# Reordered tail pipeline: expert add-back, third normalisation, u3 transposes and the per-layer-embedding gate matmuls across ScalarE, VectorE and TensorE

A Trainium2 kernel in raw Bass, reviewed for correctness before it was run.

## The reference

~~~python
import math
import jax, jax.numpy as jnp
from jax import lax
import numpy as np
D_MODEL = 1024
BATCH = 1
SEQ = 512
DEPTH = 1
D_LRU = 1024
LRU_HEADS = 16
LRU_HEAD_DIM = D_LRU // LRU_HEADS
CONV_WIDTH = 4
LRU_C = 8.0
D_POOL = 512
POOL_WINDOWS = (2, 4, 8, 16)
POOL_GROUPS = len(POOL_WINDOWS)
POOL_GROUP_DIM = D_POOL // POOL_GROUPS
D_IN = 2 * D_LRU + D_POOL + 2 * D_MODEL
N_GROUPS = 4
EXPERTS_PER_GROUP = 8
N_EXPERTS = N_GROUPS * EXPERTS_PER_GROUP
TOP_K_EXPERT = 2
D_EXPERT = 512
EXPERT_BLOCK = 256
PLE_DIM = 256
EPS = 1e-6
kernel_name = "hybrid_rglru_pool_hmoe_ple"
def rms_norm(x, g):
    xf = x.astype(jnp.float32)
    y = xf * lax.rsqrt(jnp.mean(xf * xf, axis=-1, keepdims=True) + EPS)
    return (y * g.astype(jnp.float32)).astype(x.dtype)
def causal_depthwise_conv(x, w, b):
    c = x.shape[-1]
    y = lax.conv_general_dilated(x, w[:, None, :].astype(x.dtype), window_strides=(1,),
                                 padding=[(CONV_WIDTH - 1, 0)],
                                 dimension_numbers=('NWC', 'WIO', 'NWC'),
                                 feature_group_count=c)
    return y + b.astype(x.dtype)
def _lin_rec_combine(c1, c2):
    a1, b1 = c1
    a2, b2 = c2
    return a1 * a2, a2 * b1 + b2
def rg_lru(x, w_r, b_r, w_i, b_i, lam):
    bsz, s, _ = x.shape
    xf = x.astype(jnp.float32)
    xh = xf.reshape(bsz, s, LRU_HEADS, LRU_HEAD_DIM)
    r = jax.nn.sigmoid(jnp.einsum('bshi,hij->bshj', xh, w_r.astype(jnp.float32)).reshape(bsz, s, D_LRU) + b_r.astype(jnp.float32))
    i = jax.nn.sigmoid(jnp.einsum('bshi,hij->bshj', xh, w_i.astype(jnp.float32)).reshape(bsz, s, D_LRU) + b_i.astype(jnp.float32))
    log_a = -LRU_C * r * jax.nn.softplus(-lam.astype(jnp.float32))
    a = jnp.exp(log_a)
    mult = jnp.sqrt(-jnp.expm1(2.0 * log_a))
    u = mult * (i * xf)
    _, h = lax.associative_scan(_lin_rec_combine, (a, u), axis=1)
    return h.astype(x.dtype)
def multiscale_pool(x, w_pool, scale):
    bsz, s, _ = x.shape
    xg = x.astype(jnp.float32).reshape(bsz, s, POOL_GROUPS, POOL_GROUP_DIM)
    csum = jnp.cumsum(xg, axis=1)
    pos = jnp.arange(s, dtype=jnp.float32)
    outs = []
    for g, w in enumerate(POOL_WINDOWS):
        c = csum[:, :, g]
        shifted = jnp.pad(c, ((0, 0), (w, 0), (0, 0)))[:, :s]
        count = jnp.minimum(pos + 1.0, float(w))[None, :, None]
        outs.append((c - shifted) / count - xg[:, :, g])
    pooled = jnp.stack(outs, axis=2)
    mixed = jnp.einsum('bsgc,gcd->bsgd', pooled, w_pool.astype(jnp.float32)).reshape(bsz, s, D_POOL)
    return (mixed * scale.astype(jnp.float32)).astype(x.dtype)
def hierarchical_moe(u, w_rg, b_rg, w_re, b_re, w_gate_e, w_up_e, w_down_e):
    n, d = u.shape
    uf = u.astype(jnp.float32)
    group_logits = uf @ w_rg.astype(jnp.float32) + b_rg.astype(jnp.float32)
    g_idx = jnp.argmax(group_logits, axis=-1)
    p_group = jnp.take_along_axis(jax.nn.softmax(group_logits, axis=-1), g_idx[:, None], axis=-1)
    exp_logits = (uf @ w_re.astype(jnp.float32) + b_re.astype(jnp.float32)).reshape(n, N_GROUPS, EXPERTS_PER_GROUP)
    sel = jnp.take_along_axis(exp_logits, g_idx[:, None, None], axis=1)[:, 0]
    top_v, top_i = lax.top_k(sel, TOP_K_EXPERT)
    gates = p_group * jax.nn.softmax(top_v, axis=-1)
    expert_ids = g_idx[:, None].astype(jnp.int32) * EXPERTS_PER_GROUP + top_i.astype(jnp.int32)
    a_tot = n * TOP_K_EXPERT
    flat_e = expert_ids.reshape(-1)
    flat_tok = jnp.repeat(jnp.arange(n, dtype=jnp.int32), TOP_K_EXPERT)
    flat_w = gates.reshape(-1)
    order = jnp.argsort(flat_e)
    e_s = flat_e[order]
    tok_s = flat_tok[order]
    w_s = flat_w[order]
    counts = jnp.bincount(flat_e, length=N_EXPERTS)
    padded = ((counts + EXPERT_BLOCK - 1) // EXPERT_BLOCK) * EXPERT_BLOCK
    pad_end = jnp.cumsum(padded)
    pad_start = pad_end - padded
    start = jnp.cumsum(counts) - counts
    dest = pad_start[e_s] + (jnp.arange(a_tot, dtype=jnp.int32) - start[e_s])
    num_blocks = (a_tot + N_EXPERTS * (EXPERT_BLOCK - 1) + EXPERT_BLOCK - 1) // EXPERT_BLOCK
    rows = num_blocks * EXPERT_BLOCK
    row_tok = jnp.full((rows,), n, dtype=jnp.int32).at[dest].set(tok_s)
    u_pad = jnp.concatenate([u, jnp.zeros((1, d), u.dtype)], axis=0)
    xb = u_pad[row_tok].reshape(num_blocks, EXPERT_BLOCK, d)
    block_expert = jnp.minimum(
        jnp.searchsorted(pad_end, jnp.arange(num_blocks, dtype=jnp.int32) * EXPERT_BLOCK, side='right'),
        N_EXPERTS - 1)
    def expert_block(args):
        xblk, e = args
        h = jax.nn.silu(xblk @ w_gate_e[e]) * (xblk @ w_up_e[e])
        return h @ w_down_e[e]
    y = lax.map(expert_block, (xb, block_expert)).reshape(rows, d)
    contrib = y[dest] * w_s[:, None].astype(y.dtype)
    return jax.ops.segment_sum(contrib, tok_s, num_segments=n)
def setup_inputs(seed: int = 0) -> dict:
    key = jax.random.key(seed)
    ks = jax.random.split(key, 32)
    L, D = DEPTH, D_MODEL
    nrm = lambda k, shape, scale: jax.random.normal(k, shape, jnp.float32) * scale
    a_lo, a_hi = 0.9 ** (1.0 / LRU_C), 0.999 ** (1.0 / LRU_C)
    a0 = jax.random.uniform(ks[9], (L, D_LRU), jnp.float32, a_lo, a_hi)
    return {
        "x": nrm(ks[0], (BATCH, SEQ, D), 1.0),
        "p": nrm(ks[1], (DEPTH, BATCH, SEQ, PLE_DIM), 1.0),
        "norm_mix_g": 1.0 + nrm(ks[2], (L, D), 0.05),
        "w_in": nrm(ks[3], (L, D, D_IN), D ** -0.5),
        "conv_w": nrm(ks[4], (L, CONV_WIDTH, D_LRU), CONV_WIDTH ** -0.5),
        "conv_b": nrm(ks[5], (L, D_LRU), 0.02),
        "w_rg": nrm(ks[6], (L, LRU_HEADS, LRU_HEAD_DIM, LRU_HEAD_DIM), LRU_HEAD_DIM ** -0.5),
        "b_rg": nrm(ks[7], (L, D_LRU), 0.02),
        "w_ig": nrm(ks[8], (L, LRU_HEADS, LRU_HEAD_DIM, LRU_HEAD_DIM), LRU_HEAD_DIM ** -0.5),
        "b_ig": nrm(ks[10], (L, D_LRU), 0.02),
        "lru_lambda": jnp.log(a0) - jnp.log1p(-a0),
        "w_pool": nrm(ks[11], (L, POOL_GROUPS, POOL_GROUP_DIM, POOL_GROUP_DIM), POOL_GROUP_DIM ** -0.5),
        "pool_scale": 1.0 + nrm(ks[12], (L, D_POOL), 0.05),
        "w_up_a": nrm(ks[13], (L, D_LRU, D), D_LRU ** -0.5),
        "w_up_b": nrm(ks[14], (L, D_POOL, D), D_POOL ** -0.5),
        "w_out": nrm(ks[15], (L, D, D), D ** -0.5),
        "norm_ffn_g": 1.0 + nrm(ks[16], (L, D), 0.05),
        "w_router_group": nrm(ks[17], (L, D, N_GROUPS), D ** -0.5),
        "b_router_group": nrm(ks[18], (L, N_GROUPS), 0.01),
        "w_router_expert": nrm(ks[19], (L, D, N_EXPERTS), D ** -0.5),
        "b_router_expert": nrm(ks[20], (L, N_EXPERTS), 0.01),
        "w_gate_e": nrm(ks[21], (L, N_EXPERTS, D, D_EXPERT), D ** -0.5),
        "w_up_e": nrm(ks[22], (L, N_EXPERTS, D, D_EXPERT), D ** -0.5),
        "w_down_e": nrm(ks[23], (L, N_EXPERTS, D_EXPERT, D), D_EXPERT ** -0.5),
        "norm_ple_g": 1.0 + nrm(ks[24], (L, D), 0.05),
        "w_ple": nrm(ks[25], (L, PLE_DIM, D), PLE_DIM ** -0.5),
        "w_ple_gate": nrm(ks[26], (L, D, D), D ** -0.5),
        "final_norm_g": 1.0 + nrm(ks[27], (D,), 0.05),
    }
def reference(x, p, norm_mix_g, w_in, conv_w, conv_b, w_rg, b_rg, w_ig, b_ig, lru_lambda,
              w_pool, pool_scale, w_up_a, w_up_b, w_out, norm_ffn_g,
              w_router_group, b_router_group, w_router_expert, b_router_expert,
              w_gate_e, w_up_e, w_down_e, norm_ple_g, w_ple, w_ple_gate, final_norm_g):
    bsz, s, d = x.shape
    h = x
    for l in range(DEPTH):
        u = rms_norm(h, norm_mix_g[l])
        z = u @ w_in[l]
        xa = z[..., :D_LRU]
        ya = z[..., D_LRU:2 * D_LRU]
        xb = z[..., 2 * D_LRU:2 * D_LRU + D_POOL]
        gate_logits = z[..., 2 * D_LRU + D_POOL:]
        xa = causal_depthwise_conv(xa, conv_w[l], conv_b[l])
        ha = rg_lru(xa, w_rg[l], b_rg[l], w_ig[l], b_ig[l], lru_lambda[l]) * jax.nn.gelu(ya)
        hb = multiscale_pool(xb, w_pool[l], pool_scale[l])
        gates = jax.nn.sigmoid(gate_logits.astype(jnp.float32)).astype(h.dtype)
        merged = gates[..., :d] * (ha @ w_up_a[l]) + gates[..., d:] * (hb @ w_up_b[l])
        h = h + merged @ w_out[l]
        u = rms_norm(h, norm_ffn_g[l])
        moe_out = hierarchical_moe(u.reshape(bsz * s, d), w_router_group[l], b_router_group[l],
                                   w_router_expert[l], b_router_expert[l],
                                   w_gate_e[l], w_up_e[l], w_down_e[l])
        h = h + moe_out.reshape(bsz, s, d)
        u = rms_norm(h, norm_ple_g[l])
        ple_gate = jax.nn.sigmoid((u @ w_ple_gate[l]).astype(jnp.float32)).astype(h.dtype)
        h = h + ple_gate * (p[l] @ w_ple[l])
    return rms_norm(h, final_norm_g)
_drawn_inputs = setup_inputs
def setup_inputs(seed=0):
    import zlib
    import numpy as np
    out = dict(_drawn_inputs(seed))
    spreads = {}
    factors = {'b_rg': 23.68,
     'b_ig': 17.827,
     'b_router_group': 3.137,
     'b_router_expert': 3.835,
     'norm_ple_g': 6.846}
    for name, (base, spread) in spreads.items():
        noise = np.random.default_rng([zlib.crc32(name.encode()), seed]).standard_normal(out[name].shape)
        drawn = base * np.exp(spread * noise) if base else spread * noise
        out[name] = __import__('jax').numpy.asarray(drawn.astype(out[name].dtype))
    for name, factor in factors.items():
        out[name] = (out[name] * factor).astype(out[name].dtype)
    return out
~~~

## The kernel before

This version passed the check below.

Parts that the change does not touch are left out, as marked.

~~~python
from contextlib import ExitStack
import concourse.bass as bass
from concourse import mybir
ALU = mybir.AluOpType
ACT = mybir.ActivationFunctionType
AX = mybir.AxisListType
F32 = mybir.dt.float32
F32R = mybir.dt.float32r
BF16 = mybir.dt.bfloat16
I32 = mybir.dt.int32
U32 = mybir.dt.uint32
P = 128
EPS = 1e-6
LRU_C = 8.0
WINDOWS = (2, 4, 8, 16)
GELU_CUBIC = 0.044715
GELU_SCALE = 1.5957691216057308
SLOTS = 8
SLOT = 4096
C = 64
UNROLL = 8
BIG = 1e30
def build(nc, x, p, norm_mix_g, w_in, conv_w, conv_b, w_rg, b_rg, w_ig, b_ig, lru_lambda, w_pool, pool_scale,
          w_up_a, w_up_b, w_out, norm_ffn_g, w_router_group, b_router_group, w_router_expert, b_router_expert,
          w_gate_e, w_up_e, w_down_e, norm_ple_g, w_ple, w_ple_gate, final_norm_g, out):
    _, S, D = x.shape
    TT = S // P
    KD = D // P
    NX = conv_w.shape[2] // P
    NB = w_up_b.shape[1] // P
    NG = b_router_group.shape[1]
    NE = b_router_expert.shape[1]
    PG = NE // NG
    FE = w_gate_e.shape[3]
    KF = FE // P
    KP = p.shape[3] // P
    NL = NG + NE
    HALF = D // 2
    FAR = 4096
# ... lines 40 to 44 left out
    FIRST_MERGE = 5
    FIRST_OUT = len(blocks) - 2
# ... lines 47 to 55 left out
    y_rows = nc.dram_tensor("expert_rows", [2 * S, D], F32, kind="Internal").ap()
    y_halves = y_rows.rearrange("r (h d) -> (r h) d", h=2)
    ctx = ExitStack()
    with ctx:
        def sb(name, shape, dt=F32):
            return ctx.enter_context(nc.sbuf_tensor(name, shape, dt))
        def sem(name):
            return ctx.enter_context(nc.semaphore(name))
# ... lines 64 to 68 left out
        PAD = WINDOWS[-1]
        W = PAD + S
# ... lines 71 to 77 left out
        junk = sb("junk", [P, D])
        h1 = r1[:, :].rearrange("p (i d) -> p i d", i=TT)
        xin = r2[:, :].rearrange("p (i d) -> p i d", i=TT)
        ha = r2[:, :].rearrange("p (c t) -> p c t", c=NX)
        u2 = r2[:, :].rearrange("p (i d) -> p i d", i=TT)
        merged = r3[:, :].rearrange("p (k t) -> p k t", k=KD)
        u2T = ring[:, 7, :].rearrange("p (k t) -> p k t", k=KD)
        diag = r3[:, 0:NX * 2 * P].rearrange("p (c w j) -> p c w j", c=NX, w=2)
        wpool = r3[:, NX * 2 * P:NX * 2 * P + NB * P].rearrange("p (g j) -> p g j", g=NB)
# ... lines 87 to 95 left out
        wsum = r3[:, o:o + 2 * W].rearrange("p (b t) -> p b t", b=2)
        uT_high = r1_r[:, :].rearrange("p (k t) -> p k t", k=KD)
        uT_low = slot_r[0][:, :].rearrange("p (k t) -> p k t", k=KD)
        ha_high = slot_r[7][:, :].rearrange("p (c t) -> p c t", c=NX)
        ha_low = r2_r[:, :].rearrange("p (c t) -> p c t", c=NX)
        hb_high = r4_r[:, :].rearrange("p (g t) -> p g t", g=NB)[:, :, PAD:W]
        hb_low = slot_r[6][:, SLOT - NB * S:SLOT].rearrange("p (g t) -> p g t", g=NB)
        merged_high = slot_r[5][:, :].rearrange("p (k t) -> p k t", k=KD)
        merged_low = r3_r[:, :].rearrange("p (k t) -> p k t", k=KD)
        def block_half(slot, h):
            return slot.rearrange("p (k f) -> p k f", k=KD)[:, 4 * h:4 * h + 4, :]
        def high_half(n, h):
            return block_half(slot_r[1 + 2 * (n % 2)][:, :], h)
# ... lines 109 to 116 left out
        yrow = r4[:, 0:4 * HALF].rearrange("p (b d) -> p b d", b=4)
        xT = junk[:, :].rearrange("p (b k c) -> p b k c", b=2, k=KD)
        o = 0
        def r3_part(n):
# ... lines 121 to 130 left out
        NV = 8 * NX + NB
# ... lines 132 to 146 left out
        rstd = sb("rstd", [P, 4 * TT])
        wrt = sb("wrt", [P, KD, NL])
        brt = sb("brt", [P, NL])
        lg = sb("lg", [P, TT, NL])
# ... lines 151 to 165 left out
        bank = [ctx.enter_context(nc.psum_tensor(f"bank{b}", [P, 512], F32)) for b in range(8)]
# ... lines 167 to 251 left out
        row_free = sem("row_free")
        y_in = [[sem(f"y_in{k}_{i}") for i in range(TT)] for k in range(2)]
        pT_psum = sem("pT_psum")
        pT_ready = sem("pT_ready")
        ple_psum = sem("ple_psum")
        ple_ready = sem("ple_ready")
        h2_ready = sem("h2_ready")
        pg_high_ready = sem("pg_high_ready")
        pg_low_ready = [sem(f"pg_low_ready{step}") for step in range(3)]
# ... lines 261 to 270 left out
        def split_high(act, n, h):
            act.wait_ge(half_in[n % 2][h], 16 * sum(1 for m, g in halves if m <= n and m % 2 == n % 2 and g == h))
            nc.scalar.activation(high_half(n, h), whole_half(n, h), ACT.Copy).then_inc(high_ready, 1)
        def split_low(eng, api, n, h):
            eng.wait_ge(high_ready, halves.index((n, h)) + 1)
            api.tensor_tensor(low_half(n, h), whole_half(n, h), high_half(n, h),
                              ALU.subtract).then_inc(low_ready[low_engine[n, h]], 1)
        gate_steps = ((0, slice(0, KD)), (1, slice(0, KD // 2)), (1, slice(KD // 2, KD)))
        def gate_low(eng, api, step):
            h, ks = gate_steps[step]
            eng.wait_ge(pg_high_ready, step + 1)
# ... lines 282 to 288 left out
        T_PLE = 0
        T_PG = T_PLE + 1
# ... lines 291 to 293 left out
        pT = ring[:, s0, KP * D + TT * KP * P:KP * D + 2 * TT * KP * P].rearrange("p (k t) -> p k t", k=KP)
        y_back = ring[:, 5:7, :].rearrange("p s (i k d) -> p (s i) k d", i=2, k=2)
        ple = ring[:, 7, :].rearrange("p (i d) -> p i d", i=TT)
        u3 = u2
        u3T_high = slot_r[0][:, :].rearrange("p (k t) -> p k t", k=KD)
        u3T_low = merged_low
        psig = r4[:, 0:2 * HALF].rearrange("p (b d) -> p b d", b=2)
        final_gain = r4[:, 2 * HALF:4 * HALF]
        def ple_bank(q):
            return bank[(0, 1, 2, 3, 6, 7)[q % 6]]
        def gate_part(kind, h):
            of = {"whole": ring[:, T_PG + h, :], "low": slot_r[T_PG + h][:, :], "high": slot_r[T_PG + 2 + h][:, :]}[kind]
            return of.rearrange("p (k f) -> p k f", k=KD)
        block = ctx.enter_context(nc.Block())
        @block.sync
        def _(sp):
# ... lines 310 to 330 left out
            for n, h in halves:
# ... lines 332 to 339 left out
                if (n, h) == (FIRST_OUT, 1):
                    for i in range(TT):
                        sp.dma_start(h1[:, i, :], x[0, i * P:(i + 1) * P, :]).then_inc(x_back[i], 16)
            def load_expert(m, e):
                n, k, w = m, (KD, KD, KF)[m % 3], (w_gate_e, w_up_e, w_down_e)[m % 3]
                src = w[0, e].rearrange("(k p) n -> p k n", p=P) if isinstance(e, int) else \
                    w[0, bass.ds(e, 1)].rearrange("o (k p) n -> p (o k) n", p=P)
                sp.dma_start(wslot(n, k), src).then_inc(slot_full[n % SLOTS], 16)
# ... lines 348 to 357 left out
            with sp.Fori(0, rounds) as r:
                with sp.Fori(0, NE // UNROLL) as g:
# ... lines 360 to 372 left out
                    with sp.Else():
# ... lines 374 to 376 left out
                        wait_expert_read(3 * UNROLL + 1)
                        sp.dma_start(wslot(T_PG, KD), wg[:, :, 0:HALF]).then_inc(slot_full[T_PG], 16)
            sp.wait_ge(row_free, rounds * NE + 4)
            for i in range(TT):
                for k in range(2):
                    sp.dma_start(y_back[:, i, k, :], y_rows[k * S + i * P:k * S + (i + 1) * P, :]).then_inc(y_in[k][i], 16)
            sp.dma_start(wslot(T_PG + 1, KD), wg[:, :, HALF:D]).then_inc(slot_full[T_PG + 1], 16)
            sp.dma_start(final_gain, final_norm_g.partition_broadcast(P)).then_inc(final_gain_in, 16)
            for q in range(2 * TT):
                i, part = q // 2, slice((q % 2) * HALF, (q % 2 + 1) * HALF)
                sp.wait_ge(final_ready, q + 1)
                sp.dma_start(out[0, i * P:(i + 1) * P, part], u3[:, i, part]).then_inc(stored, 16)
            sp.wait_ge(stored, 16 * 2 * TT)
        @block.gpsimd
        def _(pool):
# ... lines 392 to 454 left out
            with pool.Fori(0, rounds) as r:
                with pool.Fori(0, NE // UNROLL) as g:
# ... lines 457 to 466 left out
                    for m in (UNROLL - 2, UNROLL - 1):
                        release_row(n0, m)
            gate_low(pool, nc.gpsimd, 0)
            gate_low(pool, nc.gpsimd, 2)
        @block.scalar
        def _(act):
# ... lines 473 to 479 left out
            def norm(q, src):
                after(nc.scalar.activation(junk[:, :], src, ACT.Square, accum_out=ssq[:, q:q + 1]))
                nc.scalar.activation(std[:, q:q + 1], ssq[:, q:q + 1], ACT.Sqrt, bias=eps[:, 0:1],
                                     scale=1.0 / D).then_inc(std_done, 1)
            def copy_transposed(q, dst, banks):
                i, h = q // 2, q % 2
                act.wait_ge(ut_psum, q + 1)
# ... lines 487 to 491 left out
            for i in range(TT):
# ... lines 493 to 496 left out
                if i >= 1:
                    copy_transposed(2 * i - 2, uT_high, (4, 5, 6, 7))
                    copy_transposed(2 * i - 1, uT_high, (4, 5, 6, 7))
            copy_transposed(2 * TT - 2, uT_high, (4, 5, 6, 7))
            copy_transposed(2 * TT - 1, uT_high, (4, 5, 6, 7))
            split_high(act, 0, 1)
            for h in range(2):
# ... lines 504 to 546 left out
            def merge_gate(kind, j):
                t = position[kind, j]
                act.wait_ge(tile_done, t + 1)
                if kind == "gb":
                    nc.scalar.activation(merged[:, j, :], bank[t % 4][:, :], ACT.Sigmoid).then_inc(gate_b_ready, 1)
                else:
                    if j >= 4:
                        act.wait_ge(merged_sum, j - 3)
# ... lines 555 to 558 left out
            for t, (kind, c) in enumerate(tiles):
                n = t // 4
                if n >= 1 and (n + 1, t % 4) in halves:
                    split_high(act, n + 1, t % 4)
                if n == FIRST_MERGE and t % 4 < 2:
                    for d in range(2):
                        pool_scaled(2 * (t % 4) + d)
# ... lines 566 to 576 left out
                if kind == "ua":
                    merged_split(c)
                if t >= 2 and tiles[t - 2][0] == "xa":
                    lru_gates(tiles[t - 2][1])
            act.dma_start(gain[:, :], norm_ffn_g[0].partition_broadcast(P)).then_inc(gain_in, 16)
            for i in range(TT):
                act.wait_ge(h1_ready, TT + i + 1)
                norm(TT + i, h1[:, i, :])
                if i >= 1:
                    copy_transposed(2 * (TT + i - 1), u2T, (4, 5, 6, 7))
                    copy_transposed(2 * (TT + i - 1) + 1, u2T, (4, 5, 6, 7))
            def copy_logits(part):
                act.wait_ge(lgT_psum, part + 1)
# ... lines 590 to 592 left out
            copy_logits(0)
            copy_transposed(4 * TT - 2, u2T, (4, 5, 6, 7))
            copy_transposed(4 * TT - 1, u2T, (4, 5, 6, 7))
            copy_logits(1)
            act.wait_ge(gdiff_ready, 1)
# ... lines 598 to 606 left out
                nc.scalar.activation(xrow, bank[0][:, :], ACT.Copy).then_inc(xrow_ready, 1)
            def copy_xT(b, n):
                act.wait_ge(xT_psum, n)
                nc.scalar.activation(xT[:, b, :, :].rearrange("p (h j) c -> p j h c", h=2),
                                     bank[4][:, :].rearrange("p (j h c) -> p j h c", j=4, h=2), ACT.Copy).then_inc(xT_ready, 1)
            copy_rows(1)
            copy_xT(0, 1)
            with act.Fori(0, rounds) as r:
                with act.Fori(0, NE // UNROLL) as g:
                    n0 = act.snap((r * (NE // UNROLL) + g) * UNROLL)
                    for m in range(UNROLL):
                        b = m % 2
                        act.wait_ge(gate_up_psum, n0 + (m + 1))
                        nc.scalar.activation(sig, bank[2][:, 0:FE // 2], ACT.Sigmoid).then_inc(sig_ready, 1)
                        copy_rows(n0 + (m + 2))
                        copy_xT(1 - b, n0 + (m + 2))
            last = act.snap(rounds * (16 * 3 * NE // SLOTS))
            def gate_high(step):
                h, ks = gate_steps[step]
                act.wait_ge(slot_full[T_PG + h], last + slots_at(T_PG + h))
                nc.scalar.activation(gate_part("high", h)[:, ks, :], gate_part("whole", h)[:, ks, :],
                                     ACT.Copy).then_inc(pg_high_ready, 1)
            def copy_ple(q):
                act.wait_ge(ple_psum, q + 1)
                nc.scalar.activation(ple[:, q // 2, (q % 2) * HALF:(q % 2 + 1) * HALF], ple_bank(q)[:, :],
                                     ACT.Copy).then_inc(ple_ready, 1)
            gate_high(0)
            after(nc.scalar.activation(std[:, 2 * TT:2 * TT + 1], eps[:, :], ACT.Sqrt))
            for q in range(4):
                copy_ple(q)
            for i in range(TT):
                act.wait_ge(h2_ready, i + 1)
                norm(2 * TT + i, h1[:, i, :])
                if i < 2:
                    copy_ple(4 + 2 * i)
                    copy_ple(5 + 2 * i)
                if i >= 1:
                    copy_transposed(2 * (2 * TT + i - 1), u3T_high, (4, 5, 6, 7))
                    copy_transposed(2 * (2 * TT + i - 1) + 1, u3T_high, (4, 5, 6, 7))
                if i >= 2:
                    gate_high(i - 1)
            copy_transposed(6 * TT - 2, u3T_high, (4, 5, 6, 7))
            copy_transposed(6 * TT - 1, u3T_high, (4, 5, 6, 7))
            for q in range(2 * TT):
                act.wait_ge(pg_psum, q + 1)
                if q >= 2:
                    act.wait_ge(h3_ready, q - 1)
                nc.scalar.activation(psig[:, q % 2, :], bank[q % 4][:, :], ACT.Sigmoid).then_inc(pg_sig, 1)
                if q >= TT:
                    after(nc.scalar.activation(std[:, 2 * TT + q:2 * TT + q + 1], eps[:, :], ACT.Sqrt))
                    act.wait_ge(h3_ready, q + 1)
                    norm(2 * TT + q, h1[:, q - TT, :])
        @block.vector
        def _(dve):
            v = nc.vector
            steps = 0
            def after(ins):
                nonlocal steps
                steps += 1
                ins.then_inc(dve_chain, 1)
                dve.wait_ge(dve_chain, steps)
            def normalise(q, src, dst):
                dve.wait_ge(std_done, q + 1)
                after(v.reciprocal(rstd[:, q:q + 1], std[:, q:q + 1]))
                v.scalar_tensor_tensor(out=dst, in0=src, scalar=rstd[:, q:q + 1], in1=gain[:, :], op0=ALU.mult,
                                       op1=ALU.mult).then_inc(norm_done, 1)
            def uT_split(q, high=uT_high, low=uT_low):
                i, h = q // 2 % TT, q % 2
                dve.wait_ge(ut_ready, q + 1)
                part = slice(4 * h, 4 * h + 4), slice(i * P, (i + 1) * P)
                v.tensor_tensor(low[:, part[0], part[1]], bank[4 + q % 4][:, :].rearrange("p (k t) -> p k t", k=4),
                                high[:, part[0], part[1]], ALU.subtract).then_inc(ut_low, 1)
            dve.wait_ge(gain_in, 16)
            for i in range(TT):
                normalise(i, xin[:, i, :], xin[:, i, :])
                if i >= 1:
                    uT_split(2 * i - 2)
                    uT_split(2 * i - 1)
            uT_split(2 * TT - 2)
            uT_split(2 * TT - 1)
            dve.wait_ge(const_ready, 8)
            dve.wait_ge(vec_psum, 1)
# ... lines 689 to 710 left out
            def conv(c):
# ... lines 712 to 714 left out
                for d in (1, 2, 3):
                    ins = v.scalar_tensor_tensor(out=y[:, d:S], in0=z[:, 0:S - d], scalar=tap(3 - d, c), in1=y[:, d:S],
                                                 op0=ALU.mult, op1=ALU.add)
                    if d < 3:
                        after(ins)
                    else:
                        ins.then_inc(conv_done, 1)
            def lru(c):
# ... lines 723 to 753 left out
            def merge_up(kind, j):
                t = position[kind, j]
                dve.wait_ge(tile_done, t + 1)
                if kind == "ub":
                    dve.wait_ge(gate_b_ready, j + 1)
                    v.tensor_tensor(merged[:, j, :], merged[:, j, :], bank[t % 4][:, :], ALU.mult).then_inc(up_b_used, 1)
                else:
                    dve.wait_ge(gate_a_ready, j + 1)
                    v.tensor_tensor(gate_a(j), gate_a(j), bank[t % 4][:, :], ALU.mult).then_inc(up_a_used, 1)
# ... lines 763 to 768 left out
            def residual(q):
                t, h, i = position["out", q], q // TT, q % TT
                dve.wait_ge(tile_done, t + 1)
                dve.wait_ge(x_back[i], 16)
                res = h1[:, i, h * HALF:(h + 1) * HALF]
                v.tensor_tensor(res, res, bank[t % 4][:, :], ALU.add).then_inc(h1_ready, 1)
            for t, (kind, c) in enumerate(tiles):
# ... lines 776 to 778 left out
                if kind == "xa":
                    conv(c)
                if t >= 2 and tiles[t - 2][0] == "xa":
                    lru(tiles[t - 2][1])
                if n == FIRST_MERGE and t % 4 < 2:
                    for d in range(2):
                        pool_split(2 * (t % 4) + d)
# ... lines 786 to 788 left out
                if kind in ("ua", "ub"):
                    merge_up(kind, c)
                if t >= 1 and tiles[t - 1][0] == "ua":
                    merged_split(tiles[t - 1][1])
                if kind == "out":
# ... lines 794 to 796 left out
                    if c >= TT:
                        normalise(c, h1[:, c - TT, :], u2[:, c - TT, :])
                if low_engine.get((n + 1, t % 4)) == "vector":
                    split_low(dve, v, n + 1, t % 4)
# ... lines 801 to 806 left out
            def first_max(scores, n, best, index, cands, onehot):
                after(v.tensor_reduce(best, scores, AX.X, ALU.max))
                after(v.tensor_tensor(cands, scores, bc(best, n), ALU.is_equal))
                after(v.scalar_tensor_tensor(out=cands, in0=cands, scalar=-float(C),
                                             in1=iota[:, 0:n].unsqueeze(1).to_broadcast([P, TT, n]),
                                             op0=ALU.mult, op1=ALU.add))
                after(v.tensor_reduce(index, cands, AX.X, ALU.min))
                after(v.tensor_tensor(onehot, cands, bc(index, n), ALU.is_equal))
            def make_pick(b, e):
                where = place[:, e, :] if isinstance(e, int) else place[:, bass.ds(e, 1), :].rearrange("p o i -> p (o i)")
                v.tensor_tensor(pick[:, b, :, :], iota[:, :].unsqueeze(1).to_broadcast([P, TT, C]), bc(where, C),
                                ALU.is_equal).then_inc(pick_ready, 1)
# ... lines 819 to 826 left out
            after(v.tensor_tensor(el_g, lg[:, :, NG:NL].rearrange("p i (g e) -> p i g e", g=NG),
                                  g4[:, 1, :, :].unsqueeze(3).to_broadcast([P, TT, NG, PG]), ALU.min))
            first_max(el[:, :, :], NE, t4[:, 2, :], t4[:, 3, :], cand[:, :, :], oh1[:, :, :])
            after(v.scalar_tensor_tensor(out=el[:, :, :], in0=oh1[:, :, :], scalar=-2 * BIG, in1=el[:, :, :],
# ... lines 831 to 859 left out
            def make_info(b, e):
                src = info[:, e, :, :] if isinstance(e, int) else \
                    info[:, bass.ds(e, 1), :, :].rearrange("p o i c -> p (o i) c")
                v.tensor_copy(pinfo[:, b, :, :], src).then_inc(pick_ready, 1)
            def take_info(at):
                v.tensor_scalar(row_i[:, at:at + 1], bank[1][:, 0:1], row_base[:, 0:1], None, ALU.add).then_inc(info_ready, 1)
                v.tensor_copy(gate_c[:, at:at + 1], bank[1][:, 1:2]).then_inc(info_ready, 1)
            make_info(0, 0)
            dve.wait_ge(rounds_ready, 1)
            dve.wait_ge(info_psum, 1)
            take_info(0)
            dve.sem_inc(y_stored, 1)
            rounds = dve.value_load(rounds_i[0:1, 0:1], min_val=1, max_val=S // C)
            with dve.Fori(0, rounds) as r:
                with dve.Fori(0, NE // UNROLL) as g:
                    n0 = dve.snap((r * (NE // UNROLL) + g) * UNROLL)
                    for m in range(UNROLL):
                        b = m % 2
                        nxt = g * UNROLL + (m + 1)
                        make_pick(1 - b, nxt)
                        make_info(1 - b, nxt)
                        dve.wait_ge(sig_ready, n0 + (m + 1))
                        v.tensor_tensor(hid, sig, bank[2][:, 0:FE // 2], ALU.mult).then_inc(gated, 1)
                        dve.wait_ge(gated, n0 + (m + 1))
                        v.tensor_tensor(hid, hid, bank[2][:, FE // 2:FE], ALU.mult).then_inc(hidden_ready, 1)
                        dve.wait_ge(hT_psum, n0 + (m + 1))
                        v.tensor_copy(hT.rearrange("p (h j) c -> p j h c", h=2),
                                      bank[3][:, 0:FE // 2].rearrange("p (j h c) -> p j h c", j=2, h=2)).then_inc(hT_ready, 1)
                        dve.wait_ge(info_psum, n0 + (m + 2))
                        take_info((m + 1) % UNROLL)
                        dve.wait_ge(y_psum, n0 + (m + 1))
                        dve.wait_ge(row_free, n0 + (m + 1))
                        v.tensor_scalar(yrow[:, m % 4, :], bank[5][:, :], gate_c[:, m:m + 1], None,
                                        ALU.mult).then_inc(y_stored, 1)
                dve.wait_ge(pick_ready, r * (2 * NE) + 2 * (NE + 1))
                v.tensor_scalar(place[:, :, :], place[:, :, :], -float(C), None, ALU.add).then_inc(next_round, 1)
                dve.wait_ge(next_round, r + 1)
            dve.wait_ge(pT_psum, 1)
            for k in range(KP):
                v.tensor_copy(pT[:, k, :], bank[4 + k][:, :]).then_inc(pT_ready, 1)
            def add_experts(i):
                for k in range(2):
                    dve.wait_ge(y_in[k][i], 16)
                    ins = v.tensor_tensor(h1[:, i, :], h1[:, i, :], y_back[:, i, k, :], ALU.add)
                    if k == 0:
                        after(ins)
                    else:
                        ins.then_inc(h2_ready, 1)
            add_experts(0)
            dve.wait_ge(gain_in, 48)
            for i in range(TT):
                if i + 1 < TT:
                    add_experts(i + 1)
                normalise(2 * TT + i, h1[:, i, :], u3[:, i, :])
                if i >= 1:
                    uT_split(2 * (2 * TT + i - 1), u3T_high, u3T_low)
                    uT_split(2 * (2 * TT + i - 1) + 1, u3T_high, u3T_low)
                if i == 2:
                    gate_low(dve, v, 1)
            uT_split(6 * TT - 2, u3T_high, u3T_low)
            uT_split(6 * TT - 1, u3T_high, u3T_low)
            dve.wait_ge(h2_ready, TT)
            dve.wait_ge(ple_ready, 2 * TT)
            dve.wait_ge(final_gain_in, 16)
            for q in range(2 * TT):
                h, i = q // TT, q % TT
                cols = slice(h * HALF, (h + 1) * HALF)
                dve.wait_ge(pg_sig, q + 1)
                after(v.tensor_tensor(psig[:, q % 2, :], psig[:, q % 2, :], ple[:, i, cols], ALU.mult))
                v.tensor_tensor(h1[:, i, cols], h1[:, i, cols], psig[:, q % 2, :], ALU.add).then_inc(h3_ready, 1)
                if h == 1:
                    dve.wait_ge(h3_ready, q + 1)
                    for g in range(2):
                        part = slice(g * HALF, (g + 1) * HALF)
                        if g == 0:
                            dve.wait_ge(std_done, 3 * TT + i + 1)
                            after(v.reciprocal(rstd[:, 3 * TT + i:3 * TT + i + 1], std[:, 3 * TT + i:3 * TT + i + 1]))
                        v.scalar_tensor_tensor(out=u3[:, i, part], in0=h1[:, i, part],
                                               scalar=rstd[:, 3 * TT + i:3 * TT + i + 1], in1=final_gain[:, part],
                                               op0=ALU.mult, op1=ALU.mult).then_inc(final_ready, 1)
        @block.tensor
        def _(pe):
            def mm(*a, **k):
                return nc.tensor.matmul(*a, **k)
            pe.wait_ge(const_ready, 2)
            def transpose_rows(q, src, banks):
                i, h = q // 2, q % 2
                if h == 0:
                    pe.wait_ge(norm_done, i + 1)
                if q % (2 * TT) >= 4:
                    norm_ = q // (2 * TT)
                    pe.wait_ge(*((ut_low, q - 3), (ut_ready, q - 3), (ut_low, q - 2 * TT - 3))[norm_])
                for k in range(4):
                    ins = nc.tensor.transpose(bank[banks[q % 4]][:, k * P:(k + 1) * P],
                                              src[:, i % TT, (4 * h + k) * P:(4 * h + k + 1) * P], ident[:, :])
                ins.then_inc(ut_psum, 1)
            for q in range(2 * TT):
# ... lines 957 to 976 left out
            for t, (kind, c) in enumerate(tiles):
# ... lines 978 to 989 left out
                for g in range(k_tiles // 4):
                    for part in ("high", "low"):
                        for k in range(4 * g, 4 * g + 4):
                            if t % 4 == 0 and k % 4 == 0:
                                if part == "high":
                                    pe.wait_ge(high_ready, halves.index((n, g)) + 1)
                                else:
                                    pe.wait_ge(*lows_at(n, g))
                            if (kind, c, part) == ("out", 0, "high"):
                                pe.wait_ge(merged_low_ready, k + 1)
                            w = (high_half if part == "high" else low_half)(n, g)[:, k % 4, :]
                            for factor, x_ in enumerate(moving[kind][0:2 if part == "high" else 1]):
                                flags = dict(start=(k == 0 and part == "high" and factor == 0),
                                             stop=(k == k_tiles - 1 and part == "low"))
                                if kind == "out":
                                    ins = mm(dst, x_[:, k, (c % TT) * P:(c % TT + 1) * P], w, **flags)
                                else:
                                    ins = mm(dst, w[:, (t % 4) * P:(t % 4 + 1) * P], x_[:, k, :], **flags)
                ins.then_inc(tile_done, 1)
                if kind == "out" and c > TT:
                    transpose_rows(2 * (c - 1), u2, (4, 5, 6, 7))
                    transpose_rows(2 * (c - 1) + 1, u2, (4, 5, 6, 7))
                if t >= 2 and tiles[t - 2][0] == "xa":
                    lru_gates(tiles[t - 2][1])
                if t // 4 == FIRST_MERGE - 1 and t % 4 >= 2:
                    mix(2 * (t % 4) - 4)
                    mix(2 * (t % 4) - 3)
            pe.wait_ge(h1_ready, 2 * TT)
            def logits(part):
                for k in range(KD):
                    at = 64 * (k % 2)
                    ins = mm(bank[0][at:at + NL, logit_parts[part]], wrt[:, k, :], u2T[:, k, logit_parts[part]],
                             start=(k < 2), stop=(k >= KD - 2))
                ins.then_inc(lgT_psum, 1)
            def logits_by_token(i):
# ... lines 1025 to 1073 left out
            with pe.Fori(0, rounds) as r:
                with pe.Fori(0, NE // UNROLL) as g:
# ... lines 1076 to 1078 left out
                    for m in range(UNROLL):
                        b = m % 2
                        pe.wait_ge(xT_ready, n0 + (m + 1))
                        for which in range(2):
                            n = 3 * m + which
                            pe.wait_ge(slot_full[n % SLOTS], laps + slots_at(n))
                            w = wslot(n, KD)
                            for k in range(KD):
                                for h in range(2):
                                    ins = mm(bank[2][h * C:(h + 1) * C, which * (FE // 2):(which + 1) * (FE // 2)],
                                             xT[:, b, k, :], w[:, k, h * (FE // 2):(h + 1) * (FE // 2)],
                                             start=(k == 0), stop=(k == KD - 1))
                            ins.then_inc(gate_up_psum if which else gate_psum, 1)
                        pe.wait_ge(pick_ready, n0 * 2 + 2 * (m + 2))
                        gather(1 - b)
                        pe.wait_ge(hidden_ready, n0 + (m + 1))
                        for j in range(2):
                            ins = nc.tensor.transpose(bank[3][:, j * P:(j + 1) * P], hid[:, j * P:(j + 1) * P], ident[:, :])
                        ins.then_inc(hT_psum, 1)
                        pe.wait_ge(info_ready, n0 * 2 + 2 * (m + 1))
                        gather_info(1 - b)
                        pe.wait_ge(xrow_ready, n0 + (m + 2))
                        transpose_x()
                        n = 3 * m + 2
                        pe.wait_ge(slot_full[n % SLOTS], laps + slots_at(n))
                        pe.wait_ge(y_stored, n0 + (m + 1))
                        pe.wait_ge(hT_ready, n0 + (m + 1))
                        w = wslot(n, KF)
                        for k in range(KF):
                            for h in range(2):
                                ins = mm(bank[5][h * C:(h + 1) * C, :], hT[:, k, :], w[:, k, h * HALF:(h + 1) * HALF],
                                         start=(k == 0), stop=(k == KF - 1))
                        ins.then_inc(y_psum, 1)
            last = pe.snap(rounds * (16 * 3 * NE // SLOTS))
            pe.wait_ge(y_stored, rounds * NE + 1)
            pe.wait_ge(xT_ready, rounds * NE + 1)
            pe.wait_ge(info_ready, rounds * (2 * NE) + 2)
            pe.wait_ge(slot_full[s0], last + slots_at(T_PLE) + 16)
            for i in range(TT):
                for k in range(KP):
                    ins = nc.tensor.transpose(bank[4 + k][:, i * P:(i + 1) * P], p_rows[:, i, k * P:(k + 1) * P], ident[:, :])
            ins.then_inc(pT_psum, 1)
            pe.wait_ge(pT_ready, KP)
            for i in range(TT):
                for h in range(2):
                    q = 2 * i + h
                    if q >= 6:
                        pe.wait_ge(ple_ready, q - 5)
                    for k in range(KP):
                        ins = mm(ple_bank(q)[:, :], pT[:, k, i * P:(i + 1) * P], wple[:, k, h * HALF:(h + 1) * HALF],
                                 start=(k == 0), stop=(k == KP - 1))
                    ins.then_inc(ple_psum, 1)
            def ple_gate(q):
                h, i = q // TT, q % TT
                pe.wait_ge(ut_low, 2 * (TT + i + 1))
                if q >= 4:
                    pe.wait_ge(pg_sig, q - 3)
                cols = slice(i * P, (i + 1) * P)
                for k in range(KD):
                    if i == 0:
                        for step, (block_, ks) in enumerate(gate_steps):
                            if (block_, ks.start) == (h, k):
                                pe.wait_ge(pg_low_ready[step], 1)
                    wh, wl = gate_part("high", h)[:, k, :], gate_part("low", h)[:, k, :]
                    for p_, (still, stream) in enumerate(((u3T_high, wh), (u3T_high, wl), (u3T_low, wh))):
                        ins = mm(bank[q % 4][:, :], still[:, k, cols], stream, start=(k == 0 and p_ == 0),
                                 stop=(k == KD - 1 and p_ == 2))
                ins.then_inc(pg_psum, 1)
            for q in range(2 * TT):
                for i in ((0,), (1, 2), (3,), ())[min(q, 3)]:
                    transpose_rows(2 * (2 * TT + i), u3, (4, 5, 6, 7))
                    transpose_rows(2 * (2 * TT + i) + 1, u3, (4, 5, 6, 7))
                if q == 0:
                    pe.wait_ge(ple_ready, 2 * TT)
                ple_gate(q)
_INS = ["x", "p", "norm_mix_g", "w_in", "conv_w", "conv_b", "w_rg", "b_rg", "w_ig", "b_ig", "lru_lambda", "w_pool",
        "pool_scale", "w_up_a", "w_up_b", "w_out", "norm_ffn_g", "w_router_group", "b_router_group", "w_router_expert",
        "b_router_expert", "w_gate_e", "w_up_e", "w_down_e", "norm_ple_g", "w_ple", "w_ple_gate", "final_norm_g"]
_OUTS = [((1, 512, 1024), "float32")]
def kernel(**inputs):
    import numpy as _np
    import concourse.bacc as _bacc
    from concourse import mybir as _mybir
    from concourse.bass_utils import run_bass_kernel_spmd as _run
    nc = _bacc.Bacc("TRN2", target_bir_lowering=False, num_devices=1)
    arrays, args = {}, []
    for name in _INS:
        a = _np.ascontiguousarray(inputs[name])
        arrays[f"in_{name}_dram"] = a
        args.append(nc.dram_tensor(f"in_{name}_dram", a.shape, _mybir.dt.from_np(a.dtype), kind="ExternalInput").ap())
    for i, (shape, dtype) in enumerate(_OUTS):
        dt = _mybir.dt.from_np(_np.dtype(dtype))
        args.append(nc.dram_tensor(f"out_{i}_dram", shape, dt, kind="ExternalOutput").ap())
    build(nc, *args)
    r = _run(nc, [arrays], core_ids=[0])
    got = tuple(r.results[0][f"out_{i}_dram"] for i in range(len(_OUTS)))
    return got[0]
~~~

## The change

The change tightens the overlap in the kernel's tail. TensorE now transposes the first normalised row tile just before the last `p @ w_ple` matmul, and each later row tile in the middle of the preceding gate matmul, rather than in batches between gate groups. ScalarE and VectorE copy and split each row tile in the same trip that normalises it, and the two expert additions per tile become separate `add_choice` calls placed in the waiting gaps. The arithmetic is meant to be unchanged.

~~~diff
--- before.py
+++ after.py
@@ -639,15 +639,12 @@
                 norm(2 * TT + i, h1[:, i, :])
                 if i < 2:
                     copy_ple(4 + 2 * i)
                     copy_ple(5 + 2 * i)
-                if i >= 1:
-                    copy_transposed(2 * (2 * TT + i - 1), u3T_high, (4, 5, 6, 7))
-                    copy_transposed(2 * (2 * TT + i - 1) + 1, u3T_high, (4, 5, 6, 7))
-                if i >= 2:
+                else:
                     gate_high(i - 1)
-            copy_transposed(6 * TT - 2, u3T_high, (4, 5, 6, 7))
-            copy_transposed(6 * TT - 1, u3T_high, (4, 5, 6, 7))
+                copy_transposed(2 * (2 * TT + i), u3T_high, (4, 5, 6, 7))
+                copy_transposed(2 * (2 * TT + i) + 1, u3T_high, (4, 5, 6, 7))
             for q in range(2 * TT):
                 act.wait_ge(pg_psum, q + 1)
                 if q >= 2:
                     act.wait_ge(h3_ready, q - 1)
@@ -896,29 +893,31 @@
                 dve.wait_ge(next_round, r + 1)
             dve.wait_ge(pT_psum, 1)
             for k in range(KP):
                 v.tensor_copy(pT[:, k, :], bank[4 + k][:, :]).then_inc(pT_ready, 1)
-            def add_experts(i):
-                for k in range(2):
-                    dve.wait_ge(y_in[k][i], 16)
-                    ins = v.tensor_tensor(h1[:, i, :], h1[:, i, :], y_back[:, i, k, :], ALU.add)
-                    if k == 0:
-                        after(ins)
-                    else:
-                        ins.then_inc(h2_ready, 1)
-            add_experts(0)
+            def add_choice(i, k):
+                dve.wait_ge(y_in[k][i], 16)
+                ins = v.tensor_tensor(h1[:, i, :], h1[:, i, :], y_back[:, i, k, :], ALU.add)
+                if k == 0:
+                    after(ins)
+                else:
+                    ins.then_inc(h2_ready, 1)
+            add_choice(0, 0)
+            add_choice(0, 1)
             dve.wait_ge(gain_in, 48)
             for i in range(TT):
-                if i + 1 < TT:
-                    add_experts(i + 1)
+                if i == 0:
+                    add_choice(1, 0)
+                if i == TT - 1:
+                    gate_low(dve, v, 1)
                 normalise(2 * TT + i, h1[:, i, :], u3[:, i, :])
-                if i >= 1:
-                    uT_split(2 * (2 * TT + i - 1), u3T_high, u3T_low)
-                    uT_split(2 * (2 * TT + i - 1) + 1, u3T_high, u3T_low)
-                if i == 2:
-                    gate_low(dve, v, 1)
-            uT_split(6 * TT - 2, u3T_high, u3T_low)
-            uT_split(6 * TT - 1, u3T_high, u3T_low)
+                if i == 0:
+                    add_choice(1, 1)
+                elif i + 1 < TT:
+                    add_choice(i + 1, 0)
+                    add_choice(i + 1, 1)
+                uT_split(2 * (2 * TT + i), u3T_high, u3T_low)
+                uT_split(2 * (2 * TT + i) + 1, u3T_high, u3T_low)
             dve.wait_ge(h2_ready, TT)
             dve.wait_ge(ple_ready, 2 * TT)
             dve.wait_ge(final_gain_in, 16)
             for q in range(2 * TT):
@@ -1117,12 +1116,17 @@
             for i in range(TT):
                 for k in range(KP):
                     ins = nc.tensor.transpose(bank[4 + k][:, i * P:(i + 1) * P], p_rows[:, i, k * P:(k + 1) * P], ident[:, :])
             ins.then_inc(pT_psum, 1)
+            def transpose_u3(i):
+                transpose_rows(2 * (2 * TT + i), u3, (4, 5, 6, 7))
+                transpose_rows(2 * (2 * TT + i) + 1, u3, (4, 5, 6, 7))
             pe.wait_ge(pT_ready, KP)
             for i in range(TT):
                 for h in range(2):
                     q = 2 * i + h
+                    if q == 2 * TT - 1:
+                        transpose_u3(0)
                     if q >= 6:
                         pe.wait_ge(ple_ready, q - 5)
                     for k in range(KP):
                         ins = mm(ple_bank(q)[:, :], pT[:, k, i * P:(i + 1) * P], wple[:, k, h * HALF:(h + 1) * HALF],
@@ -1134,8 +1138,10 @@
                 if q >= 4:
                     pe.wait_ge(pg_sig, q - 3)
                 cols = slice(i * P, (i + 1) * P)
                 for k in range(KD):
+                    if k == KD // 2 and q < TT - 1:
+                        transpose_u3(q + 1)
                     if i == 0:
                         for step, (block_, ks) in enumerate(gate_steps):
                             if (block_, ks.start) == (h, k):
                                 pe.wait_ge(pg_low_ready[step], 1)
@@ -1144,11 +1150,8 @@
                         ins = mm(bank[q % 4][:, :], still[:, k, cols], stream, start=(k == 0 and p_ == 0),
                                  stop=(k == KD - 1 and p_ == 2))
                 ins.then_inc(pg_psum, 1)
             for q in range(2 * TT):
-                for i in ((0,), (1, 2), (3,), ())[min(q, 3)]:
-                    transpose_rows(2 * (2 * TT + i), u3, (4, 5, 6, 7))
-                    transpose_rows(2 * (2 * TT + i) + 1, u3, (4, 5, 6, 7))
                 if q == 0:
                     pe.wait_ge(ple_ready, 2 * TT)
                 ple_gate(q)
 _INS = ["x", "p", "norm_mix_g", "w_in", "conv_w", "conv_b", "w_rg", "b_rg", "w_ig", "b_ig", "lru_lambda", "w_pool",
~~~

## The check

The check is the build for the chip, then a run in the instruction-level simulator with its race detector on. The run must end, and the outputs must be finite and agree with the reference within bounds. The ways it can end:

A. it passes
B. a data race: two accesses to the same memory (SBUF, PSUM or DRAM) that nothing orders, a PSUM bank conflict among them
C. a semaphore race: a wait that different increments can meet, or an increment or clear that is not ordered with a wait and can change what the wait sees
D. deadlock or hang: instructions wait on each other for ever, whether the build finds the cycle, the simulator stops, or the run times out
E. NaN or inf turns up in an output or on the way
F. wrong values: finite, but they differ from the reference by more than the check allows
G. a read of memory that was never written or still holds another tile's data, or an access out of bounds
H. the build refuses the kernel: no space, an operand or instruction that the hardware rules do not allow, or a check of the builder such as low-precision accumulation
I. the chip stops the program with an error

## The review, before the run

Sizes: TT = 4, KD = 8, KP = 2, HALF = 512. The third norm uses transpose indices q = 16..23.

**Semaphore order and deadlock.**
- `transpose_u3(0)` waits for `norm_done` 9. That needs `std_done` 9, then `h2_ready` 1 from `add_choice(0, 1)`. ScalarE runs `norm(8)` before `copy_ple(4)`, and those copies need only PE groups 4 and 5, already issued. No cycle.
- `ple_gate(0)` waits for `ut_low` 10, from splits 16 and 17, whose transposes precede it on PE.
- `transpose_u3(1)` needs `norm_done` 10. VectorE reaches `normalise(9)` after split 17, and ScalarE reaches `norm(9)` after `copy_transposed(17)`. Tiles 2 and 3 repeat this inside gates 1 and 2.
- `gate_low(dve, v, 1)` needs `pg_high_ready` 2. `gate_high(1)` runs on ScalarE in trip 2, before VectorE's trip 3. Closed.
- `ut_psum`, `ut_ready`, `ut_low`, `norm_done` and `h2_ready` keep their order and totals.

**PSUM banks.**
- Transposes 16 and 17 use banks 4 and 5, last read by the pT copies; `pe.wait_ge(pT_ready, KP)` covers them.
- Transposes 18 and 19 use banks 6 and 7, which held ple groups 4 and 5. They now run inside `ple_gate(0)`, after `pe.wait_ge(ple_ready, 2 * TT)`. Safe.
- Transposes 20..23 wait for `ut_low` 9..12, so the earlier split has drained each bank.
- Gate accumulation stays in banks 0..3, so transposes in the middle of a group do not touch it.

**VectorE data.** `add_choice(i, 0)` ends with `after`, so the second add sees the first. `normalise` follows `h2_ready` through ScalarE's `std_done`. `u3T_low` lies in r3, which the finished expert loop has released.

**SBUF slot 0: least trusted.** `u3T_high = slot_r[0][:, :]` covers all 4096 columns of ring slot 0. `pT` lives in `ring[:, s0, KP * D + TT * KP * P:...]`, columns 3072..4095. The offsets leave 0..2047 for `wple` and 2048..3071 for `p_rows`.

The lines defining `s0` are not shown, but `T_PLE = 0` and the other slots are taken: 1–2 gate whole and low, 3–4 gate high, 5–6 `y_back`, 7 `ple`. So `s0` is 0, and the transposed output deliberately reuses the ple operands' memory.

Before the change, transpose 16 was issued after all eight ple groups. `ut_psum` 17 therefore meant that `wple` was dead, because matmuls complete in program order (the Trainium skill, PSUM page). Now `if q == 2 * TT - 1: transpose_u3(0)` raises `ut_psum` to 17 and 18 before ple group 7 is issued.

Group 7 reads `wple[:, k, h * HALF:(h + 1) * HALF]` with h = 1: columns 512..1023 and 1536..2047. `copy_transposed(16)` writes k = 0..3 of row tile 0: columns 0..127, 512..639, 1024..1151 and 1536..1663. The ranges 512..639 and 1536..1663 collide.

ScalarE's path to that write is `norm(8)`, `copy_ple(4)`, `copy_ple(5)` and the `ut_psum` wait. This proves `ple_psum` 6 and PE progress through transpose 16, never `ple_psum` 8. PE's own `pe.wait_ge(ple_ready, q - 5)` asks only for 2, long satisfied, so it does not put the read before the write either.

The PE read and the ScalarE write are unordered, and they happen close together in time. Only an unseen wait in the omitted body of `copy_transposed` could save it, and the earlier order gave no reason for one. If the write lands first, the second half of the last row tile's `p @ w_ple` would also be wrong, but the detector should report the race first. A repair is to issue `transpose_u3(0)` after group 7, or to make ScalarE wait for `ple_psum` 8 before `copy_transposed(16)`.

**Shapes, dtypes, numerics.** Access patterns, dtypes and the order of the three gate products are unchanged.

Chances: A 6%, B 86%, C 1%, D 2%, E 0.5%, F 3%, G 1%, H 0.3%, I 0.2%.

Forecast: B

## The result

The version failed with a data race.

~~~text
RaceCondition: Single-core race (core 0)
WRITE(ring_rounded0_49) without proper synchronization with prior op READ(ring) which is PE instruction #3498, but this WRITE is only synchronized with PE instructions through #3493.
Prior Instruction I-4456 :  PE Matmult wait:S[ple_ready]>=2 out=[dt.float32@bank1_set:[[512, 128], [1, 512]]] in=[dt.float32@ring_set+512:[[32768, 128], [1, 512]], dt.float32@ring_set+3456:[[32768, 128], [1, 128]]] start_tensor_calc=True stop_tensor_calc=False tile_size=(128, 128) tile_position=(0, 0) 
Current Instruction I-1030 : ACT Activation wait:S[ut_psum]>=17 out=[dt.float32r@ring_rounded0_49_set:[[4096, 128], [512, 4], [1, 128]]] in=[dt.float32@bank4_set:[[512, 128], [1, 512]], 0, 1, 0] func=ActivationFunctionType.Copy  update:S[ut_ready]++1
~~~

## The repair

A later version passed the same check. Against the failing version:

~~~diff
--- before.py
+++ after.py
@@ -1118,20 +1118,18 @@
                     ins = nc.tensor.transpose(bank[4 + k][:, i * P:(i + 1) * P], p_rows[:, i, k * P:(k + 1) * P], ident[:, :])
             ins.then_inc(pT_psum, 1)
             def transpose_u3(i):
                 transpose_rows(2 * (2 * TT + i), u3, (4, 5, 6, 7))
                 transpose_rows(2 * (2 * TT + i) + 1, u3, (4, 5, 6, 7))
             pe.wait_ge(pT_ready, KP)
             for i in range(TT):
                 for h in range(2):
                     q = 2 * i + h
-                    if q == 2 * TT - 1:
-                        transpose_u3(0)
                     if q >= 6:
                         pe.wait_ge(ple_ready, q - 5)
                     for k in range(KP):
                         ins = mm(ple_bank(q)[:, :], pT[:, k, i * P:(i + 1) * P], wple[:, k, h * HALF:(h + 1) * HALF],
                                  start=(k == 0), stop=(k == KP - 1))
                     ins.then_inc(ple_psum, 1)
             def ple_gate(q):
                 h, i = q // TT, q % TT
                 pe.wait_ge(ut_low, 2 * (TT + i + 1))
@@ -1144,18 +1142,19 @@
                     if i == 0:
                         for step, (block_, ks) in enumerate(gate_steps):
                             if (block_, ks.start) == (h, k):
                                 pe.wait_ge(pg_low_ready[step], 1)
                     wh, wl = gate_part("high", h)[:, k, :], gate_part("low", h)[:, k, :]
                     for p_, (still, stream) in enumerate(((u3T_high, wh), (u3T_high, wl), (u3T_low, wh))):
                         ins = mm(bank[q % 4][:, :], still[:, k, cols], stream, start=(k == 0 and p_ == 0),
                                  stop=(k == KD - 1 and p_ == 2))
                 ins.then_inc(pg_psum, 1)
+            transpose_u3(0)
             for q in range(2 * TT):
                 if q == 0:
                     pe.wait_ge(ple_ready, 2 * TT)
                 ple_gate(q)
 _INS = ["x", "p", "norm_mix_g", "w_in", "conv_w", "conv_b", "w_rg", "b_rg", "w_ig", "b_ig", "lru_lambda", "w_pool",
         "pool_scale", "w_up_a", "w_up_b", "w_out", "norm_ffn_g", "w_router_group", "b_router_group", "w_router_expert",
         "b_router_expert", "w_gate_e", "w_up_e", "w_down_e", "norm_ple_g", "w_ple", "w_ple_gate", "final_norm_g"]
 _OUTS = [((1, 512, 1024), "float32")]
 def kernel(**inputs):
~~~

## Which parts matter

Each of these was run through the same check:

- only the part of the repair at lines 1127 to 1128 (from `if q == 2 * TT - 1:`) of the failing version: deadlocked ("DeadlockException: Deadlock detected! / simulate(): machine quiescent with 23 timeline(s) still parked — deadlock: /   core 0 I-1030: parked on SemWait { wait: SyncWait { sync_type: semaphore, id: 132, ant_name: Some("ut_psum"), wait_mode: sem_ge_imm, wait_value: Some(17), wait_reg: None }, receive_overhead_ns: 8 }")
- only the part of the repair at lines 1153 to 1153 (from `for q in range(2 * TT):`) of the failing version: failed with a data race, as before

## Why

**The fault.** Two uses of ring slot 0 overlap, and two edits together removed what had ordered them.

`u3T_high = slot_r[0][:, :]` is all 4096 columns of ring slot 0. The `ple` operands lie in the same memory. In the tool's message the matmul reads `ring_set+512` and `ring_set+3456`.

The offset 3456 is `pT` with k = 0, i = 3: `KP * D + TT * KP * P` = 3072, plus 3 × 128. The offset 512 is `wple` with k = 0, h = 1. With i = 3 and h = 1, q is 7, so this is ple group 7. The rest fits: `ple_bank(7)` is bank 1, and `pe.wait_ge(ple_ready, q - 5)` asks for 2.

The writer waits for `ut_psum` 17, so it is `copy_transposed(16)`: row tile 0, k = 0..3, in the printed pattern of four runs of 128 at step 512. It writes columns 0..127, 512..639, 1024..1151 and 1536..1663. Group 7 reads `wple` at 512..1023 and 1536..2047, so both halves of its contraction are hit. The `pT` columns it reads are not.

On PE, `if q == 2 * TT - 1:` puts `transpose_u3(0)` before group 7. The fourth transpose of index 16 raises `ut_psum` to 17, the four transposes of index 17 follow, and then comes the first matmul of group 7. That is the tool's gap: synchronised through #3493, four more instructions, then #3498.

ScalarE comes to its write through `norm(8)`, `copy_ple(4)`, `copy_ple(5)` and the `ut_psum` wait. The copies prove `ple_psum` 6, and the `ut_psum` wait, through PE's program order, proves the seventh group as well; group 7 is the eighth.

**Both halves of the change matter.** Before it, PE issued transpose 16 after all eight groups. ScalarE also ran `copy_ple(6)` and `copy_ple(7)` before `copy_transposed(16)`, which itself proved `ple_psum` 8. The change moved the transpose up on PE and the copy up on ScalarE, and so removed both guards.

**The repair.** It deletes the early call (lines 1127 to 1128) and calls `transpose_u3(0)` after the ple loop. `ut_psum` 17 now follows group 7 on PE, and matmuls complete in program order (the Trainium skill, "PSUM — Partial Sum Buffer"), so `wple` is dead before ScalarE writes. This is a real order and does not merely silence the check.

The runs show that both parts are needed:
- With only the late call added, the early call stays and the race remains.
- With only the early call deleted, nothing issues transposes 16 and 17. ScalarE, in trip 0, stops at `copy_transposed(16)` for `ut_psum` 17, as the tool says. It has copied six ple groups; `copy_ple(6)` comes in trip 1.
- PE, after the ple loop, meets `pe.wait_ge(ple_ready, 2 * TT)`, which asks for 8, before `ple_gate(0)` and its `transpose_u3(1)`, the next increment of `ut_psum`. So PE waits for ScalarE and ScalarE for PE. PE's place is read from the code; the message printed names only ScalarE's wait.

The transposes in the middle of the gate groups, the same-trip copies and splits, and the `add_choice` split all remain in the passing version. Given the later transpose call, they do no harm.

**Not settled.** Placing `copy_ple(6)` and `copy_ple(7)` before `copy_transposed(16)`, with the early transpose kept, should also order the pair. That was not run.

## On a chip

Yes, it could do harm: the engines run in parallel and unsynchronised access to the same memory is a real hazard (the Trainium skill, "Trainium Architecture — The Big Picture"). If ScalarE's write landed first, group 7 would multiply by transposed activations in place of weights, so columns 512..639 of the last 128 rows of `p @ w_ple` would be wrong, and the final norm would spread the error along those rows. Whether the write wins that race on a chip was not run.

## The review in hindsight

The review named the right letter and the right pair: `copy_transposed(16)` on ScalarE against ple group 7 on PE. The deciding step was to compare columns inside slot 0 and then list what ScalarE had proved on its way: "This proves `ple_psum` 6 and PE progress through transpose 16, never `ple_psum` 8."

Two flaws are real. For the old version it credited only PE's order, "transpose 16 was issued after all eight ple groups". The deleted ScalarE lines show a second guard: `copy_transposed(2 * (2 * TT + i - 1), ...)` first ran at i = 1, after `copy_ple(6)` and `copy_ple(7)`. Reading that hunk for what the old position had proved would have shown that the race takes both moves.

It also overstated the damage with "the second half of the last row tile's `p @ w_ple` would also be wrong". Its own ranges, 512..639 and 1536..1663, both fall on output columns 512..639: 128 of the 512.

## What to carry to other kernels

When a producer moves earlier, look up what its destination still holds and find the last reader of those bytes. A semaphore raised by an in-order engine says nothing of instructions issued after the one that carries the increment, so it does not protect a reader left after it. When two engines are reordered in one change, list what each old position had proved: here the old order had two guards over the same bytes, and the change removed both.
